# A change to a kernel

A Trainium2 kernel in raw Bass. Each change is traced through the code before it is run; then its result is given, and at the end why.

## The inputs

From the reference program:

~~~python
D_MODEL = 1024
BATCH = 1
SEQ = 1024
DEPTH = 1
D_MIX = 2 * D_MODEL
GLA_HEADS = 4
GLA_DV = D_MIX // 2
GLA_DK = GLA_DV // 2
GLA_HEAD_K = GLA_DK // GLA_HEADS
GLA_HEAD_V = GLA_DV // GLA_HEADS
GLA_GATE_RANK = 16
GLA_GATE_TAU = 16.0
GLA_CHUNK = 64
SSD_DINNER = D_MIX - GLA_DV
SSD_HEADDIM = 64
SSD_HEADS = SSD_DINNER // SSD_HEADDIM
SSD_GROUPS = 2
SSD_HPG = SSD_HEADS // SSD_GROUPS
SSD_STATE = 64
SSD_CONV = 4
SSD_CHUNK = 64
SSD_CONV_DIM = SSD_DINNER + 2 * SSD_GROUPS * SSD_STATE
IN_SIZES = (GLA_DK, GLA_DK, GLA_DV, GLA_DV, GLA_GATE_RANK, SSD_DINNER, SSD_CONV_DIM, SSD_HEADS)
D_IN_PROJ = GLA_DK * 2 + GLA_DV * 2 + GLA_GATE_RANK + SSD_DINNER + SSD_CONV_DIM + SSD_HEADS
MEM_LEN = 256
MEM_HEADS = 4
MEM_HEAD_DIM = D_MODEL // MEM_HEADS
PEER_HEADS = 8
PEER_N_KEYS = 128
PEER_EXPERTS = PEER_N_KEYS * PEER_N_KEYS
PEER_KEY_DIM = 128
PEER_HALF = PEER_KEY_DIM // 2
PEER_TOPK = 16
PEER_BLOCK = 64
DEEPNORM_ALPHA = (2.0 * DEPTH) ** 0.25
LN_EPS = 1e-5
~~~

The reference program's inputs, by name, type and shape:

~~~text
x: float32 [1, 1024, 1024]
mem: float32 [1, 256, 1024]
w_in: float32 [1, 1024, 5408]
gla_wg2: float32 [1, 16, 512]
gla_bg: float32 [1, 512]
gla_norm_g: float32 [1, 256]
ssd_conv_w: float32 [1, 4, 1280]
ssd_conv_b: float32 [1, 1280]
ssd_dt_bias: float32 [1, 16]
ssd_a_log: float32 [1, 16]
ssd_d: float32 [1, 16]
ssd_norm_g: float32 [1, 1024]
w_out: float32 [1, 2048, 1024]
ln1_g: float32 [1, 1024]
ln1_b: float32 [1, 1024]
ca_wq: float32 [1, 1024, 1024]
ca_wk: float32 [1, 1024, 1024]
ca_wv: float32 [1, 1024, 1024]
ca_wo: float32 [1, 1024, 1024]
ln2_g: float32 [1, 1024]
ln2_b: float32 [1, 1024]
peer_wq: float32 [1, 1024, 1024]
peer_keys: float32 [1, 2, 128, 64]
peer_u: float32 [1, 16384, 1024]
peer_v: float32 [1, 16384, 1024]
ln3_g: float32 [1, 1024]
ln3_b: float32 [1, 1024]
~~~

## The kernel

This version passes the check below. Parts that the changes do not touch are left out, as marked.

~~~python
from contextlib import ExitStack
import math
import concourse.bass as bass
from concourse import mybir
F32 = mybir.dt.float32
F32R = mybir.dt.float32r
U32 = mybir.dt.uint32
BF16 = mybir.dt.bfloat16
ALU = mybir.AluOpType
ACT = mybir.ActivationFunctionType
AX = mybir.AxisListType.X
P = 128
SEQ = 1024
D = 1024
TILES = SEQ // P
KC = D // P
MEM = 256
HEADS_CA = 4
MEM_SCALE = (D // HEADS_CA) ** -0.5
PHEADS = 8
NKEYS = 128
TOPK = 16
PICKS = PHEADS * TOPK
LAG = TOPK + 4
U_NEAR = 5
# ... lines 26 to 32 stand in the diff
FINAL = TOPK
ALPHA = 2.0 ** 0.25
LN_EPS = 1e-5
LEAST = -3.0e38
GLA_BLOCKS = 4
GATE_TAU = 16.0
Q_SCALE = P ** -0.5
RANK = 16
LOWS = 64
DT_ROW = 32
HEADS_SSD = 16
XBC_BLOCKS = 10
CONV = 4
KINDS = 6
LEVELS = 7
RMS_EPS = 1e-6
MIX_STEPS = 5
W_SOON = 10
BANDS = ((0, 2, 16), (2, 2, 8), (4, 4, 4), (8, 8, 2))
CELLS = sum(rows * width for _, rows, width in BANDS)
FIRST_HEADS = 3
CHUNKS = 40
GATES_CHUNK = 39
FRONT_STAGES = 58
FRONTS_AT = 20
SPAN = 45
STAGE_SLOTS = 45
CHUNK_SLOTS = 43
VALUES_AT = 1
KEEP_AT = STAGE_SLOTS + CHUNK_SLOTS + 1
STAGE_AT = {0: 0, 2: 1, 13: 10, 14: 11, 16: 13, 17: 14, 18: 15, 20: 16, 31: 25, 33: 26, 34: 27, 35: 28, 36: 29, 38: 30,
            40: 31, 51: 40, 53: 41, 54: 42, 56: 44, **{4 + q: 2 + q for q in range(8)}, **{22 + q: 17 + q for q in range(8)},
            **{42 + q: 32 + q for q in range(8)}}
GATHERED = 6
DENSE = TILES - GATHERED
DT = DENSE * P
KEPT = 6
HALF_KEYS = NKEYS // 2
TOKENS = 8
GROUPS = DT // TOKENS
GROUP_TICKS = GROUPS
HALF_TICKS = GROUP_TICKS + 2 * HALF_KEYS
SPREAD_PACE = 2
HALF_UNITS = SPREAD_PACE * GROUP_TICKS + 2 * HALF_KEYS
STREAM = 3
WEIGHED = 3
WT_STEPS = 3
NEAR_AT = 8
TAIL_STEPS = 4
def allocators(nc, ctx):
# ... lines 83 to 86 left out
    def sem(name):
        return ctx.enter_context(nc.semaphore(name))
# ... lines 89 to 99 left out
def shared_memory(nc, sb, sem):
    return dict(x_r=rounded(nc, "x_parts", [P, 2, KC, SEQ]), tables_r=rounded(nc, "tables_rounded", [P, 2 * KC * D]),
# ... lines 102 to 105 left out
                far=sb("far_rows", [P, U_RING - U_NEAR + V_RING - V_NEAR, D], F32), ident=sb("ident", [P, P], F32), wv_loaded=sem("wv_loaded"), wo_loaded=sem("wo_loaded"), h1_loaded=sem("h1_loaded"))
# ... lines 107 to 159 left out
        sb, psum, sem = allocators(nc, ctx)
# ... lines 161 to 593 left out
        sb, psum, sem = allocators(nc, ctx)
# ... lines 595 to 627 left out
        bank = [psum(f"mix_bank{i}", [P, D], F32) for i in range(4)]
# ... lines 629 to 1212 left out
def attend_and_retrieve(nc, a, h1_dram, h2_dram, out, shared, kept):
    with ExitStack() as ctx:
        sb, psum, sem = allocators(nc, ctx)
# ... lines 1216 to 1238 left out
        h2 = sb("h2", [P, 2, D], F32)
# ... lines 1240 to 1246 left out
        idx_v = sb("idx_v", [P, KEPT, PICKS], mybir.dt.int32)
        gates_v = sb("gates_v", [P, KEPT, PICKS], F32)
        idx = sb("idx", [P, KEPT, PICKS], mybir.dt.int32)
# ... lines 1250 to 1253 left out
        bidx = sb("bidx", [P, PHEADS, TOPK], U32)
        vidx_f = vidx[:, :, :].bitcast(F32)
        place_half = (vals[:, PHEADS:2 * PHEADS, :].rearrange("p h k -> p (h k)"), best[:, :, :].rearrange("p h k -> p (h k)"))
        gexp = bidx[:, :, :].bitcast(F32)
        gsum = sb("gsum", [P, PHEADS], F32)
        ginv = sb("ginv", [P, PHEADS], F32)
        negmax = sb("negmax", [P, HEADS_CA], F32)
        rowmax = sb("rowmax", [P, HEADS_CA], F32)
        psums = sb("prob_sums", [P, HEADS_CA], F32)
        pinv = sb("prob_inv", [P, HEADS_CA], F32)
        stats = sb("stats3", [P, 2, 2, 6], F32)
        moments = sb("moments3", [P, 2, 2], F32)
        std = sb("std3", [P, 2], F32)
        rstd = sb("rstd3", [P, 2], F32)
        acc = psum("acc", [P, D], F32)
        small = psum("small3", [P, D], F32)
        wide = psum("wide3", [P, 2 * D], F32)
        h2_near = wide[:, D:2 * D]
        picksT_near = wide[:, 0:3 * DT].rearrange("p (w t) -> p w t", w=3)
        chosen = tables[:, :, :, :].rearrange("p a k n -> p (a k n)").rearrange("p (i t) -> p i t", t=DT)
        dense_h2 = tables[:, 1, KC - DENSE:KC, :]
        stream = pwq[:, :, :].rearrange("p k n -> p (k n)")
        uT_ring = stream[:, 0:STREAM * D].rearrange("p (s k e) -> p s k e", s=STREAM, k=KC)
        vb_ring = stream[:, STREAM * D:2 * STREAM * D].rearrange("p (s n) -> p s n", s=STREAM)
        dense_hT = stream[:, 2 * STREAM * D:2 * STREAM * D + KC * DT].rearrange("p (k t) -> p k t", k=KC)
        hot2 = work[:, 0:2 * D].rearrange("p (s t i) -> p s t i", s=2, t=TOKENS)
        hot1 = work[:, 2 * D:3 * D].rearrange("p (s t i) -> p s t i", s=2, t=TOKENS)
        gelu_d = work[:, 3 * D:3 * D + WEIGHED * DT].rearrange("p (s t) -> p s t", s=WEIGHED)
        wT_h = work_r[:, 3 * D:3 * D + WEIGHED * DT].rearrange("p (s t) -> p s t", s=WEIGHED)
        wT_l = shared["tables_r"][:, :].rearrange("p (i t) -> p i t", t=DT)
        vb_h = ln_r[:, 0:2, :]
        vb_l = kept["pwq_r"][:, STREAM * D:2 * STREAM * D].rearrange("p (s n) -> p s n", s=STREAM)
        last_h2 = work[:, 0:2 * D].rearrange("p (e n) -> p e n", e=DENSE)
        final_rows = tables[:, :, :, :].rearrange("p a k n -> p (a k) n")
        final_spread = work[:, 2 * D:2 * D + FINAL * QUAD].rearrange("p (s n) -> p s n", s=FINAL)
        picksT = h1[:, 0:3 * DT].rearrange("p (w t) -> p w t", w=3)
        HALF_D = D // 2
        emptied = [x[:, 0:SIDE, :].rearrange("p k n -> p (k n)") for x in (idx_v, gates_v, idx)]
        emptied = [emptied[0].bitcast(F32), emptied[1], emptied[2].bitcast(F32), work[:, 2 * D + HALF_D:3 * D]]
        held = emptied[0:3] + [work[:, 3 * D:3 * D + HALF_D]]
        wqT_loaded, ln_loaded = sem("wqT_loaded"), sem("ln3_loaded")
        first_done, first_copied = sem("first_done"), sem("first_copied")
        GROUP_BLOCKS = D // MEM
        lower, upper = wide[:, 0:D], wide[:, D:2 * D]
        score_place = (acc, acc, acc, small, lower, acc, small, lower)
        value_place = (acc, small) * (KC // 2)
        VALUES_FREED = tuple(range(-1, KC - 1))
        HEADS, VALUES_TURNED, SCORES_A = 0, 2, 4
        QUERIES, KEY_SCORES, SCORES_B = 5, 6, 7
        SCORE_STEPS = (4, 7, 8, 9, 10, 11, 12, 13)
# ... lines 1304 to 1310 stand in the diff
        w_ready = sem("w_ready")
        diag_ready = sem("diag_ready")
        v_used = sem("v_used")
        acc_copied = sem("acc_copied")
        h2_stored, h2_loaded, h2_near_ready = sem("h2_stored"), sem("h2_loaded"), sem("h2_near_ready")
        dense_loaded, dense_turned, dense_ready = sem("dense_h2_loaded"), sem("dense_turned"), sem("dense_ready")
        picks_ready, picks_turned, picksT_ready = sem("picks_ready"), sem("picks_turned"), sem("picksT_ready")
        hot_step, hot_ready = sem("hot_step"), sem("hot_ready")
        chosen_made, chosen_ready = sem("chosen_made"), sem("chosen_ready")
        uT_landed = [sem(f"uT_landed{i}") for i in range(STREAM)]
        vb_landed = [sem(f"vb_landed{i}") for i in range(STREAM)]
        uT_used, vb_used = sem("uT_used"), sem("vb_used")
        gelu_d_done, wT_ready = sem("gelu_d_done"), sem("wT_ready")
        vb_h_ready, vb_l_ready = sem("vb_h_ready"), sem("vb_l_ready")
        last_loaded = sem("last_h2_loaded")
        y3_ready = sem("y3_ready")
        y3_stored = sem("y3_stored")
        var3_ready, std3_ready = sem("var3_ready"), sem("std3_ready")
        h1T_made, h1T_ready = sem("h1T_made"), sem("h1T_ready")
        att_made = sem("att_made")
        negmax_ready = sem("negmax_ready")
        probs_exp = sem("probs_exp")
        probs_ready = sem("probs_ready")
        pinv_ready = sem("pinv_ready")
        probsT_made, probsT_ready = sem("probsT_made"), sem("probsT_ready")
        ca_made = sem("ca_made")
        var2_ready, std2_ready = sem("var2_ready"), sem("std2_ready")
        h2_ready = sem("h2_ready")
        h2T_made, h2T_ready = sem("h2T_made"), sem("h2T_ready")
        pq_made, pq_ready = sem("pq_made"), sem("pq_ready")
        keyscores_made, keyscores_ready = sem("keyscores_made"), sem("keyscores_ready")
        gate_logits, gate_exp = sem("gate_logits"), sem("gate_exp")
        idx_ready, idx_v_ready, gates_ready = sem("idx_ready"), sem("idx_v_ready"), sem("gates_ready")
        gates_made = sem("gates_made")
        comb_ready = sem("comb_ready")
        front_step, pick_step = sem("front_step"), sem("pick_step")
        tail_step = sem("tail_step")
        part_kept, part_step = sem("part_kept"), sem("part_step")
        SLOTS = GATHERED * PICKS
        PICKS_AT = FRONTS_AT + (TILES - 2) * SPAN + STAGE_SLOTS + CHUNK_SLOTS + 1
        FROM_SBUF = 3
        TURN_AT = PICKS_AT - CHUNK_SLOTS // 2
        DENSE_AT = PICKS_AT + 2
        DENSE_END = SLOTS - 16
        FIRST_TICK = (SPREAD_PACE * GROUP_TICKS + 3) * (DENSE_END - DENSE_AT) // (2 * HALF_UNITS)
        NEAR_END = DENSE_AT + FIRST_TICK - 4
        def tiles(body, last):
            for t in range(GATHERED):
                body(t, t % 2)
            last(GATHERED, 0)
        def near(t, n):
            slot = PICKS * t + n
            return slot < NEAR_END and n >= (NEAR_AT if t > 0 else 0) or BACK_AT <= slot < BACK_END
        def begins(f):
            return FRONTS_AT + (f - 1) * SPAN
        def stages_at(slot):
            return [(f, n) for f in range(1, TILES) for n, at in sorted(STAGE_AT.items()) if at == slot - begins(f)]
        def chunks_at(slot):
            return [(f, c) for f in range(1, TILES) for c in range(CHUNKS)
                    if c * CHUNK_SLOTS // CHUNKS == slot - begins(f) - STAGE_SLOTS]
        def keeps_at(slot):
            return [(f, slot - begins(f) - KEEP_AT) for f in range(1, GATHERED)
                    if 0 <= slot - begins(f) - KEEP_AT < SIDE * SIDE // 2]
        def tick_slot(tick):
            b, r = tick // HALF_TICKS, tick % HALF_TICKS
            units = b * HALF_UNITS + SPREAD_PACE * min(r, GROUP_TICKS) + max(r - GROUP_TICKS, 0)
            return DENSE_AT + units * (DENSE_END - DENSE_AT) // (2 * HALF_UNITS)
        BACK_AT = tick_slot(HALF_TICKS) + NEAR_AT
        BACK_END = tick_slot(HALF_TICKS + GROUP_TICKS + 3) - 4
        def ticks_at(slot):
            return [tick for tick in range(2 * HALF_TICKS) if tick_slot(tick) == slot]
        def block_tick(i, late):
            b, j = i // HALF_KEYS, i % HALF_KEYS
            return b * HALF_TICKS + GROUP_TICKS + (j if j < 2 else 2 * j - 2) + late
        def split_tick(i):
            b, j = i // HALF_KEYS, i % HALF_KEYS
            return b * HALF_TICKS + GROUP_TICKS + min(2 * j + 1, HALF_KEYS - 2 + j)
        def split_at(tick):
            return [i for i in range(NKEYS) if split_tick(i) == tick]
        def final_place(g):
            return g - (SLOTS - FINAL)
        def u_row(g):
            at = g % U_RING
            return u_near[:, at, :] if at < U_NEAR else far[:, at - U_NEAR, :]
        def v_row(g):
            at = g % V_RING
            if final_place(g) >= 0:
# ... lines 1398 to 1404 stand in the diff
                return final_spread[:, final_place(g), :]
            return spread_near[:, at, :]
        def lagged(t, s, n):
            return (t, s, n - LAG) if n >= LAG else (t - 1, 1 - s, PICKS + n - LAG)
        with nc.Block() as block:
            @block.sync
            def _(sp):
                def next_h1(f):
                    sp.wait_ge(h2_ready, f)
                    if f >= 2:
                        sp.wait_ge(h2_stored, 16 * (f - 1))
                        sp.wait_ge(h2T_made, f)
                    sp.dma_start(h1[:, :], h1_dram[f]).then_inc(h1_loaded, 16)
                def store_h2(f):
                    sp.wait_ge(h2_ready, f + 1)
                    sp.dma_start(h2_dram[f], pre2).then_inc(h2_stored, 16)
                def load_h2(t):
                    sp.wait_ge(h2_stored, 16 * t)
                    if t >= 2:
                        sp.wait_ge(y3_stored, 16 * (t - 1))
                    sp.dma_start(h2[:, t % 2, :], h2_dram[t]).then_inc(h2_loaded, 16)
                def store_y3(t, turn, source):
                    sp.wait_ge(y3_ready, turn)
                    sp.dma_start(out[t], source).then_inc(y3_stored, 16)
                def load_uT(i):
                    if i == 0:
                        sp.wait_ge(pq_made, TILES)
                    if i >= STREAM:
                        sp.wait_ge(uT_used, i - STREAM + 1)
                    sp.dma_start(uT_ring[:, i % STREAM, :, :], peer_uT[i]).then_inc(uT_landed[i % STREAM], 16)
                def load_vb(i):
                    if i >= STREAM:
                        sp.wait_ge(vb_used, i - STREAM + 1)
                    sp.dma_start(vb_ring[:, i % STREAM, :], peer_v[i * NKEYS:(i + 1) * NKEYS, :]
                                 ).then_inc(vb_landed[i % STREAM], 16)
                def load_dense_h2():
                    sp.wait_ge(h2_stored, 16 * (TILES - 1))
                    sp.wait_ge(ca_made, TILES)
                    sp.dma_start(dense_h2, h2_dram[GATHERED:TILES].rearrange("e p n -> p e n")
                                 ).then_inc(dense_loaded, 16)
                def load_last_h2():
                    sp.wait_ge(chosen_made, 2 * GROUPS)
                    sp.dma_start(last_h2, h2_dram[GATHERED:TILES].rearrange("e p n -> p e n")
                                 ).then_inc(last_loaded, 16)
                for dst, source in ((iota[:, :], a["iota"]), (norm2, a["ln"][:, 0:2, :]), (keys[:, :], a["keysT"])):
                    sp.dma_start(dst, source).then_inc(consts_loaded, 16)
                sp.dma_start(wqT, a["wqT"]).then_inc(wqT_loaded, 16)
                sp.dma_start(pwq[:, :, :], a["peer_wq"]).then_inc(pwq_loaded, 16)
                next_h1(1)
                for slot in range(SLOTS):
# ... lines 1455 to 1460 left out
                            if f < TILES - 1:
                                next_h1(f + 1)
                            if f == 1:
                                load_h2(1)
                            if f == TILES - 1:
                                load_dense_h2()
                    t, n = slot // PICKS - 1, slot % PICKS
                    if t >= 0 and n == LAG + 8:
                        store_y3(t, t + 1, h2[:, t % 2, :])
                        if t + 2 < GATHERED:
                            load_h2(t + 2)
                    if slot == begins(TILES - 1) + STAGE_SLOTS:
                        for i in range(STREAM):
                            load_uT(i)
                            load_vb(i)
                    for i in range(STREAM, NKEYS):
                        if tick_slot(block_tick(i - STREAM, 1)) == slot:
                            load_uT(i)
                        if tick_slot(block_tick(i - STREAM, 5)) == slot:
                            load_vb(i)
                    if slot == tick_slot(HALF_TICKS + GROUP_TICKS + 8):
                        load_last_h2()
                for e in range(DENSE):
                    store_y3(GATHERED + e, GATHERED + e, last_h2[:, e, :])
                store_y3(GATHERED - 1, TILES, h2[:, (GATHERED - 1) % 2, :])
                sp.wait_ge(y3_stored, 16 * TILES)
            @block.gpsimd
            def _(pool):
                def gather_u(t, s, n):
                    g = PICKS * t + n
                    if t == 0 and n in (0, FIRST_HEADS * TOPK):
                        pool.wait_ge(idx_ready, 1 if n == 0 else 2)
                    elif n == 0:
                        pool.wait_ge(idx_ready, t + 2)
                    if g == U_NEAR + KEYS_ROW:
                        pool.wait_ge(first_done, VALUE_TABLE)
                    if g >= U_RING:
                        pool.wait_ge(dot_done, g - U_RING + 1)
                    pool.indirect_dma_start(out=u_row(g), out_offset=None, in_=peer_u,
                                            in_offset=bass.IndirectOffsetOnAxis(ap=idx[:, t % KEPT, n:n + 1], axis=0)
                                            ).then_inc(u_landed[g % U_RING], 16)
                def gather_v(t, s, n):
                    g = PICKS * t + n
                    if g == 0:
                        pool.wait_ge(first_done, VALUE_TABLE)
                    if t == 0 and n in (0, FIRST_HEADS * TOPK):
                        pool.wait_ge(idx_v_ready, 1 if n == 0 else 2)
                    elif n == 0:
                        pool.wait_ge(idx_v_ready, t + 2)
# ... lines 1510 to 1516 stand in the diff
                def body(t, s):
                    for n in range(PICKS):
                        gather_u(t, s, n)
                        if n >= LAG or t > 0:
                            gather_v(*lagged(t, s, n))
                def last(t, s):
                    for n in range(LAG):
                        gather_v(*lagged(t, s, n))
                tiles(body, last)
            @block.tensor
# ... lines 1527 to 1547 stand in the diff
                        last = pe.transpose(small[:, k * P:(k + 1) * P], source[:, k * P:(k + 1) * P], ident[:, :])
                    return last
                def front(f, s, n):
                    if n == 0:
                        pe.wait_ge(h1_loaded, 16 * (f + 1))
                        pe.wait_ge(keyscores_ready, f)
                        if f == 1:
                            pe.wait_ge(first_copied, FIRST_ALL)
                        to_T(h1).then_inc(h1T_made, 1)
                    if 4 <= n < 12:
                        q = n - 4
                        if q == 0:
                            pe.wait_ge(h1T_ready, f)
                            pe.wait_ge(keyscores_ready, f)
                        for k in range(2 * (q % 4), 2 * (q % 4) + 2):
                            c = q // 4
                            last = pe.matmul(wide[:, c * 512:(c + 1) * 512], hT[:, k, :],
                                             mem_scores_w[:, k, c * 512:(c + 1) * 512],
                                             start=(k == 0), stop=(k == KC - 1))
                        if q == 7:
                            last.then_inc(att_made, 1)
                    if n == 18:
                        if f > 0:
                            pe.wait_ge(probs_ready, f)
                        to_T(probs).then_inc(probsT_made, 1)
                    if 22 <= n < 30 and f > 0:
                        q = n - 22
                        if q == 0:
                            pe.wait_ge(probsT_ready, f + 1)
                        for k in range(2 * (q % 4), 2 * (q % 4) + 2):
                            c = q // 4
                            last = pe.matmul(wide[:, c * 512:(c + 1) * 512],
                                             hT[:, k, :],
                                             mem_values_w[:, k, c * 512:(c + 1) * 512],
                                             start=(k == 0), stop=(k == KC - 1))
                        if q == 7:
                            last.then_inc(ca_made, 1)
                    if n == 38:
                        pe.wait_ge(h2_ready, f + 1)
                        if f == 0:
                            pe.wait_ge(first_copied, SCORES_A)
                        to_T(h2[:, 0, :] if f == 0 else pre2).then_inc(h2T_made, 1)
                    if 42 <= n < 50:
                        q = n - 42
                        if q == 0:
                            pe.wait_ge(h2T_ready, f + 1)
                            pe.wait_ge(pwq_loaded, 16)
                        for k in range(KC):
                            last = pe.matmul(small[:, q * P:(q + 1) * P], pwq[:, k, q * P:(q + 1) * P],
                                             hT[:, k, :], start=(k == 0), stop=(k == KC - 1))
# ... lines 1598 to 1683 left out
                def first_heads():
                    pe.wait_ge(probsT_ready, 1)
                    for c in range(KC):
                        h = c // per_head
                        for m in range(MEM // P):
                            last = pe.matmul(acc[:, c * P:(c + 1) * P], values[:, m, c * P:(c + 1) * P],
# ... lines 1690 to 1700 left out
                def turn_values(g):
                    for b in range(GROUP_BLOCKS):
                        c = g * GROUP_BLOCKS + b
                        for m in range(MEM // P):
                            at = b * MEM + m * P
                            last = pe.transpose((acc, small)[g][:, at:at + P], values[:, m, c * P:(c + 1) * P], ident[:, :])
# ... lines 1707 to 1752 left out
                pick_queries((4, 5, 6, 7, 3)).then_inc(pq_made, 1)
                score_table(1, SCORES_A + 1)
                pe.wait_ge(pq_ready, 1)
                pe.wait_ge(first_copied, KEY_SCORES + 1)
                key_scores(range(FIRST_HEADS, PHEADS), (wide, small)).then_inc(keyscores_made, 1)
                score_table(2, SCORES_B + 1)
                pe.wait_ge(keyscores_ready, 1)
                score_table(3, KEY_SCORES + 1)
                score_table(4, KEY_SCORES + 1)
                score_table(5, SCORES_B + 2)
                score_table(6, SCORES_B + 3)
                score_table(7, SCORES_B + 4)
                pe.wait_ge(first_copied, VALUE_TABLE)
                def body(t, s):
                    for n in range(PICKS):
                        if n >= LAG or t > 0:
                            combine(*lagged(t, s, n))
                        slot = PICKS * t + n
                        for f, stage in stages_at(slot):
                            front(f, f % 2, stage)
                        if VALUES_AT <= slot < VALUES_AT + KC:
                            value_table(slot - VALUES_AT)
                        if slot == TURN_AT:
                            turn_dense()
                        if slot == PICKS_AT:
                            turn_picks()
                        for tick in ticks_at(slot):
                            dense(tick)
                def last(t, s):
                    for n in range(LAG):
                        combine(*lagged(t, s, n))
                tiles(body, last)
            @block.scalar
            def _(act):
                def gelus(t, h):
                    act.wait_ge(dot_done, PICKS * t + TOPK * (h + 1))
                    if PHEADS * t + h >= 2:
                        act.wait_ge(w_ready, PHEADS * t + h - 1)
                    for r in range(SIDE):
                        for c in range(SIDE):
                            last = act.activation(
                                gelu_v[r * QUAD:(r + 1) * QUAD, h % 2, :].rearrange("p (b c) -> p b c", c=SIDE)[:, :, c],
                                act_u[c * QUAD:(c + 1) * QUAD, h % 2, :].rearrange("p (b r) -> p b r", r=SIDE)[:, :, r],
                                ACT.Gelu)
                    last.then_inc(gelu_done, 1)
                def spread(t, s, n):
                    h, j = n // TOPK, n % TOPK
                    if j == 0:
                        act.wait_ge(w_ready, PHEADS * t + h + 1)
                    g = PICKS * t + n
# ... lines 1803 to 1809 stand in the diff
                    if n == 2:
                        act.wait_ge(h1T_made, f)
                        act.activation(turned, small[:, :],
                                       ACT.Copy).then_inc(h1T_ready, 1)
                    if n == 14:
                        act.wait_ge(negmax_ready, f)
                        for h in range(HEADS_CA):
                            last = act.activation(probs[:, h * MEM:(h + 1) * MEM], wide[:, h * MEM:(h + 1) * MEM],
                                                  ACT.Exp, bias=negmax[:, h:h + 1], scale=MEM_SCALE,
                                                  accum_out=psums[:, h:h + 1])
                        last.then_inc(probs_exp, 1)
                    if n == 17:
                        act.wait_ge(pinv_ready, f)
                        for h in range(HEADS_CA):
                            at = probs[:, h * MEM:(h + 1) * MEM]
                            last = act.activation(at, at, ACT.Copy, scale=pinv[:, h:h + 1])
                        last.then_inc(probs_ready, 1)
                    if n == 20:
                        act.wait_ge(probsT_made, f + 1)
                        act.activation(turned, small[:, :], ACT.Copy).then_inc(probsT_ready, 1)
                    if n == 33:
                        act.wait_ge(var2_ready, f + 1)
                        act.activation(std[:, 0:1], moments[:, 0, 1:2], ACT.Sqrt,
                                       bias=eps[:, :]).then_inc(std2_ready, 1)
                    if n == 40:
                        act.wait_ge(h2T_made, f + 1)
                        act.activation(turned, small[:, :],
                                       ACT.Copy).then_inc(h2T_ready, 1)
                    if n == 51:
                        act.wait_ge(pq_made, f + 1)
                        act.activation(probs, small[:, :],
                                       ACT.Copy).then_inc(pq_ready, 1)
                    if n == 56:
                        act.wait_ge(keyscores_made, f + 1)
                        if f > 0:
                            act.wait_ge(idx_ready, f + 1)
                        for c, half in enumerate((wide[:, 0:D], small[:, :])):
                            last = act.activation(scores[:, c * D:(c + 1) * D], half, ACT.Copy)
                        last.then_inc(keyscores_ready, 1)
                def bring_near(t):
                    act.wait_ge(dot_done, PICKS * t)
                    act.wait_ge(h2_loaded, 16 * t)
                    act.activation(h2_near, h2[:, t % 2, :], ACT.Copy).then_inc(h2_near_ready, 1)
                def gate_exps(hs, turn):
                    act.wait_ge(gate_logits, turn)
                    act.activation(gexp[:, hs[0]:hs[-1] + 1, :], gexp[:, hs[0]:hs[-1] + 1, :],
                                   ACT.Exp).then_inc(gate_exp, 1)
                def keep(f, n):
                    pairs = [(i // SIDE, i % SIDE) for i in (2 * n, 2 * n + 1)]
                    at = f % KEPT
# ... lines 1860 to 1862 left out
                    for to, source in ((idx_v[:, at, :], idx[:, at, :]),
                                       (gates_v[:, at, :], gexp.rearrange("p h k -> p (h k)"))):
                        for r, c in pairs:
                            last = act.activation(
                                to[r * QUAD:(r + 1) * QUAD, :].rearrange("p (b c) -> p b c", c=SIDE)[:, :, c],
                                source[c * QUAD:(c + 1) * QUAD, :].rearrange("p (b r) -> p b r", r=SIDE)[:, :, r],
                                ACT.Copy)
                            if (r, c) == (SIDE - 1, SIDE - 1):
# ... lines 1871 to 1880 left out
                def empty_wide(t):
# ... lines 1882 to 1888 left out
                    act.activation(h2_near, h2[:, t % 2, :], ACT.Copy).then_inc(h2_near_ready, 1)
# ... lines 1890 to 1940 left out
                for half in range(2):
                    at = slice(half * D // 2, (half + 1) * D // 2)
                    copy_first(heads[:, at], acc[:, at], HEADS + half)
                copy_first(shared["arena3"][:, 0:D], acc[:, :], VALUES_TURNED)
# ... lines 1945 to 1956 left out
                act.activation(h2_near, h2[:, 0, :], ACT.Copy).then_inc(h2_near_ready, 1)
# ... lines 1958 to 1969 left out
                def body(t, s):
                    for n in range(PICKS):
# ... lines 1972 to 1983 left out
                        slot = PICKS * t + n
# ... lines 1985 to 2011 left out
            def _(dve):
                def dot(t, s, n):
                    g = PICKS * t + n
# ... lines 2015 to 2020 left out
                    against = h2_near if near(t, n) else h2[:, s, :]
# ... lines 2022 to 2025 left out
                def weigh(t, s, h):
# ... lines 2027 to 2029 left out
                    if PHEADS * t + h >= 2:
                        dve.wait_ge(diag_ready, PICKS * t + TOPK * (h - 1))
# ... lines 2032 to 2048 left out
                def norm3_a(turn, y3, total, done, count, parts=()):
                    at = TAIL_STEPS * (turn - 1)
                    dve.wait_ge(done, count)
                    dve.scalar_tensor_tensor(y3, y3, ALPHA, total, ALU.mult, ALU.add).then_inc(acc_copied, 1)
                    dve.wait_ge(acc_copied, turn)
                    if parts:
                        dve.wait_ge(part_kept, 2)
                        for n, part in enumerate(parts):
                            half = y3[:, n * HALF_D:(n + 1) * HALF_D]
                            last = dve.tensor_tensor(half, half, part, ALU.add)
                        last.then_inc(part_step, 1)
                        dve.wait_ge(part_step, turn - GATHERED + 1)
                    norm_stats(y3, 1, tail_step, at + 1).then_inc(var3_ready, 1)
# ... lines 2062 to 2070 left out
                def front(f, s, n):
# ... lines 2072 to 2096 left out
                    if n == 36:
                        dve.tensor_tensor(h2[:, 0, :] if f == 0 else pre2, pre2, gain[:, 1, :],
                                          ALU.add).then_inc(h2_ready, 1)
                def regroup(to, source):
                    for r in range(SIDE):
                        for c in range(SIDE):
                            last = dve.tensor_copy(
                                to[r * QUAD:(r + 1) * QUAD, :].rearrange("p (b c) -> p b c", c=SIDE)[:, :, c],
                                source[c * QUAD:(c + 1) * QUAD, :].rearrange("p (b r) -> p b r", r=SIDE)[:, :, r])
# ... lines 2106 to 2265 left out
                    def names(first, n):
                        return iota[:, first:first + n].unsqueeze(1).to_broadcast([P, TOKENS, n])
                    dve.tensor_tensor(hot1[:, q % 2, :, :], names(b * HALF_KEYS, HALF_KEYS), per_token(0, HALF_KEYS),
                                      ALU.is_equal).then_inc(hot_step, 1)
                    dve.tensor_tensor(hot2[:, q % 2, :, :], names(0, NKEYS), per_token(1, NKEYS), ALU.is_equal)
                    dve.wait_ge(hot_step, turn + 1)
                    dve.tensor_tensor(hot1[:, q % 2, :, :], hot1[:, q % 2, :, :], per_token(2, HALF_KEYS),
                                      ALU.mult).then_inc(hot_ready, 1)
                def dense_weigh(i):
                    dve.wait_ge(gelu_d_done, i + 1)
                    dve.wait_ge(chosen_ready, GROUPS * (i // HALF_KEYS + 1))
                    at = chosen[:, i % HALF_KEYS, :]
                    dve.tensor_tensor(at, at, gelu_d[:, i % WEIGHED, :], ALU.mult).then_inc(wT_ready, 1)
                    dve.wait_ge(wT_ready, WT_STEPS * i + 1)
                    dve.tensor_copy(wT_h[:, i % WEIGHED, :], at).then_inc(wT_ready, 1)
                    dve.wait_ge(wT_ready, WT_STEPS * i + 2)
                    dve.tensor_tensor(wT_l[:, i % HALF_KEYS, :], at, wT_h[:, i % WEIGHED, :].bitcast(F32),
                                      ALU.subtract).then_inc(wT_ready, 1)
                def dense_low(i):
                    dve.wait_ge(vb_h_ready, i + 1)
                    dve.tensor_tensor(vb_l[:, i % STREAM, :], vb_ring[:, i % STREAM, :], vb_h[:, i % 2, :].bitcast(F32),
                                      ALU.subtract).then_inc(vb_l_ready, 1)
                def dense(tick):
                    b, r = tick // HALF_TICKS, tick % HALF_TICKS
                    if r < GROUP_TICKS:
                        hots(b, r)
                    at, base = r - GROUP_TICKS, b * HALF_KEYS
                    if at in (2, 3):
                        dense_weigh(base + at - 2)
                    elif at >= 4 and at % 2 == 0 and at <= 2 * HALF_KEYS - 2:
                        dense_weigh(base + at // 2)
                    for i in split_at(tick - 1):
                        dense_low(i)
                dve.memset(eps[:, :], LN_EPS).then_inc(consts_loaded, 1)
                for c in range(SIDE):
                    rows = slice(c * QUAD, (c + 1) * QUAD)
                    dve.tensor_copy(comb[rows, :], ident[rows, rows]).then_inc(comb_ready, 1)
                for n in range(18, FRONT_STAGES):
                    if n == 34:
                        dve.wait_ge(consts_loaded, 49)
                    front(0, 0, n)
                for c in range(CHUNKS):
                    top_picks(0, c, range(FIRST_HEADS), 1)
                def body(t, s):
                    for n in range(PICKS):
                        dot(t, s, n)
                        if t == 0 and 1 <= n <= CHUNKS:
                            top_picks(0, n - 1, range(FIRST_HEADS, PHEADS), 2)
                        if n % TOPK == 2 and n > TOPK:
                            weigh(t, s, n // TOPK - 1)
# ... lines 2316 to 2322 stand in the diff
                        for f, stage in stages_at(slot):
                            front(f, f % 2, stage)
                        for f, c in chunks_at(slot):
                            top_picks(f, c, range(PHEADS), f + 2)
                        for tick in ticks_at(slot):
                            dense(tick)
                        for e in range(DENSE):
                            if slot == DENSE_END + 2 + 5 * e:
                                if e == 0:
                                    dve.wait_ge(last_loaded, 16)
                                norm3_a(GATHERED + e, last_h2[:, e, :], wide[:, e * D:(e + 1) * D], vb_used, NKEYS,
                                        emptied[2 * e:2 * e + 2])
                            if slot == DENSE_END + 4 + 5 * e:
# ... lines 2336 to 2342 stand in the diff
    scanT = nc.dram_tensor("scanT_dram", (2 * GLA_BLOCKS + XBC_BLOCKS + GLA_BLOCKS, P, SEQ), F32).ap()
    nat = nc.dram_tensor("nat_dram", (3, TILES, P, D), F32).ap()
    csT = nc.dram_tensor("csT_dram", (TILES * HEADS_SSD, P), F32).ap()
    h1 = nc.dram_tensor("h1_dram", (TILES, P, D), F32).ap()
    h2 = nc.dram_tensor("h2_dram", (TILES, P, D), F32).ap()
    with ExitStack() as ctx:
        sb, psum, sem = allocators(nc, ctx)
        shared = shared_memory(nc, sb, sem)
        with ExitStack() as inner:
            scalars = inner.enter_context(nc.sbuf_tensor("scalars", [P, TILES, KINDS, HEADS_SSD], F32))
            masks = [inner.enter_context(nc.sbuf_tensor(name, shape, BF16))
                     for name, shape in (("level_mask", [P, LEVELS + 1, P]), ("tri16", [P, P]))]
            first_stage_done = project_inputs(nc, a, scanT, nat, csT, scalars, masks, shared)
            mix_tokens(nc, a, scanT, nat, csT, scalars, masks, h1, shared, first_stage_done)
        attend_and_retrieve(nc, a, h1, h2, out, shared, retrieval_constants(nc, sb, sem))
def kernel(**inputs):
    import numpy as np
    import concourse.bacc as _bacc
    from concourse import mybir as _mybir
    from concourse.bass_utils import run_bass_kernel_spmd as _run
    x = {k: np.asarray(v) for k, v in inputs.items()}
    def chunks(w):
        return w.reshape(-1, P, w.shape[-1]).transpose(1, 0, 2)
    def rows(*v):
        return np.broadcast_to(np.stack(v)[None], (P, len(v), v[0].shape[-1]))
    def columns(v):
        return v.reshape(-1, P).T
    w_in = x["w_in"][0]
    q0, k0, v0, r0, g0, z0, c0, t0 = 0, 512, 1024, 2048, 3072, 3088, 4112, 5392
    w_tr = np.concatenate([w_in[:, q0:v0], w_in[:, c0:t0]], 1)
    w_nat = np.concatenate([w_in[:, v0:g0], w_in[:, z0:c0]], 1)
    w_low = np.zeros((D, LOWS), w_in.dtype)
    w_low[:, 0:RANK] = w_in[:, g0:g0 + RANK]
    w_low[:, DT_ROW:DT_ROW + HEADS_SSD] = w_in[:, t0:t0 + HEADS_SSD]
    u = np.arange(P)
    masks = [((u[None] >> lv) % 2 == 1) & ((u[:, None] >> lv) == (u[None] >> lv) - 1) for lv in range(LEVELS)]
    masks.append(u[:, None] == u[None])
    firsts, pair = [], 0
    for _, count, width in BANDS:
        firsts += [pair + width * i for i in range(count)]
        pair += count * width
    import ml_dtypes
    given = {
        "x": x["x"].reshape(TILES, P, D),
        "xT": chunks(x["x"][0].T),
        "w_low": chunks(w_low),
        "w_tr": np.stack([chunks(w_tr[:, i:i + P]) for i in range(0, w_tr.shape[1], P)]),
        "w_nat": np.stack([chunks(w_nat[:, i:i + 512]) for i in range(0, w_nat.shape[1], 512)]),
        "wg2": x["gla_wg2"][0],
        "small_cols": np.concatenate([columns(x["gla_bg"][0]),
# ... lines 2393 to 2422 left out
~~~

## The check

Each version is built for the chip and then run in the instruction-level simulator with its race detector on. The run must end, and the outputs must be finite and agree with the reference within bounds. A version can fail by a data race, a semaphore race, a deadlock, NaN or inf, wrong values, a read of memory that it has not written, or a refusal by the build. The simulator fills memory that was never written with NaN and refuses most reads of bytes that still belong to an earlier tile.

## Change 1, to the kernel above

~~~diff
--- before.py
+++ after.py
@@ -26,7 +26,8 @@
 U_RING = 8
 V_NEAR = 8
 V_RING = 8
-V_QUADS = 2
+V_PAIRS = 4
+PAIR = 2
 KEYS_ROW = 2
 QUAD = 32
 SIDE = 4
@@ -1304,7 +1305,7 @@
         VALUE_TABLE = 14
         FIRST_ALL = VALUE_TABLE + KC
         u_landed = [sem(f"u_landed{i}") for i in range(U_RING)]
-        v_landed = [sem(f"v_landed{i}") for i in range(V_QUADS)]
+        v_landed = [sem(f"v_landed{i}") for i in range(V_PAIRS)]
         final_landed = [sem(f"final_landed{i}") for i in range(FINAL // SIDE)]
         dot_done = sem("dot_done")
         gelu_done = sem("gelu_done")
@@ -1398,7 +1399,7 @@
                 return final_rows[:, final_place(g), :]
             return v_near[:, at, :]
         def v_signal(g):
-            return final_landed[final_place(g) // SIDE] if final_place(g) >= 0 else v_landed[g // SIDE % V_QUADS]
+            return final_landed[final_place(g) // SIDE] if final_place(g) >= 0 else v_landed[g // PAIR % V_PAIRS]
         def spread_row(g):
             at = g % V_RING
             if final_place(g) >= 0:
@@ -1510,7 +1511,7 @@
                     if final_place(g) == 0:
                         pool.wait_ge(vb_used, NKEYS)
                     elif V_RING <= g < SLOTS - FINAL:
-                        pool.wait_ge(v_used, (g - V_RING) // SIDE + 1)
+                        pool.wait_ge(v_used, (g - V_RING) // PAIR + 1)
                     pool.indirect_dma_start(out=v_row(g), out_offset=None, in_=peer_v,
                                             in_offset=bass.IndirectOffsetOnAxis(ap=idx_v[:, t % KEPT, n:n + 1], axis=0)
                                             ).then_inc(v_signal(g), 16)
@@ -1527,21 +1528,21 @@
             def _(pe):
                 def combine(t, s, n):
                     g = PICKS * t + n
-                    if n % SIDE < SIDE - 1:
+                    if n % PAIR < PAIR - 1:
                         return
                     pe.wait_ge(diag_ready, g + 1)
-                    if n == SIDE - 1 and t > 0:
+                    if n == PAIR - 1 and t > 0:
                         pe.wait_ge(acc_copied, t)
                     if final_place(g) >= 0:
                         pe.wait_ge(final_landed[final_place(g) // SIDE], 16 * SIDE)
                     else:
-                        pe.wait_ge(v_landed[g // SIDE % V_QUADS], 16 * SIDE * (g // SIDE // V_QUADS + 1))
+                        pe.wait_ge(v_landed[g // PAIR % V_PAIRS], 16 * PAIR * (g // PAIR // V_PAIRS + 1))
                     for half in range(2):
-                        for c in range(SIDE):
-                            at = g - SIDE + 1 + c
+                        for at in range(g - PAIR + 1, g + 1):
+                            c = at % SIDE
                             last = pe.matmul(acc[c * QUAD:(c + 1) * QUAD, half * 512:(half + 1) * 512],
                                              spread_row(at), v_row(at)[:, half * 512:(half + 1) * 512],
-                                             start=(n == SIDE - 1), stop=(n == PICKS - 1))
+                                             start=(n < SIDE), stop=(n >= PICKS - SIDE))
                     last.then_inc(v_used, 1)
                 def to_T(source):
                     for k in range(KC):
@@ -1803,7 +1804,7 @@
                     if g == 0:
                         act.wait_ge(comb_ready, SIDE)
                     if V_RING <= g < SLOTS - FINAL:
-                        act.wait_ge(v_used, (g - V_RING) // SIDE + 1)
+                        act.wait_ge(v_used, (g - V_RING) // PAIR + 1)
                     act.activation(spread_row(g), comb[:, :], ACT.Copy,
                                    scale=w_v[:, h % 2, j:j + 1]).then_inc(diag_ready, 1)
                 def front(f, s, n):
@@ -2316,7 +2317,7 @@
                         elif n == 2 and t > 0:
                             weigh(t - 1, 1 - s, PHEADS - 1)
                         if n == LAG and t > 0:
-                            norm3_a(t, h2[:, 1 - s, :], acc[:, :], v_used, PICKS // SIDE * t)
+                            norm3_a(t, h2[:, 1 - s, :], acc[:, :], v_used, PICKS // PAIR * t)
                         if n == LAG + 4 and t > 0:
                             norm3_b(t, h2[:, 1 - s, :])
                         slot = PICKS * t + n
@@ -2336,7 +2337,7 @@
                                 norm3_b(GATHERED + e, last_h2[:, e, :])
                 def last(t, s):
                     weigh(t - 1, 1 - s, PHEADS - 1)
-                    norm3_a(TILES, h2[:, 1 - s, :], acc[:, :], v_used, PICKS // SIDE * t)
+                    norm3_a(TILES, h2[:, 1 - s, :], acc[:, :], v_used, PICKS // PAIR * t)
                     norm3_b(TILES, h2[:, 1 - s, :])
                 tiles(body, last)
 def program(nc, a, out):
~~~

### Trace

1. The hunks in order.
 - Constants: `V_QUADS = 2` becomes `V_PAIRS = 4`, `PAIR = 2`.
 - `v_landed`: four semaphores in place of two.
 - `v_signal`: index `g // PAIR % V_PAIRS`.
 - `gather_v`: threshold on `v_used` is `(g - V_RING) // PAIR + 1`.
 - `combine`: runs on every odd n, two rows each; new landing count, start and stop flags for `acc`.
 - `spread`: the same new `v_used` threshold.
 - `norm3_a` calls in `body` and `last`: `PICKS // PAIR * t`.

2. Landing counts. Rows 0,1 signal v_landed[0], rows 2,3 v_landed[1], 4,5 [2], 6,7 [3], 8,9 [0] again. `combine` at g=1 waits 16*2*(0//4+1)=32 on [0]. At g=9, 9//2=4, so it waits 64 on [0]. At g=751, 751//2=375: index 3, 375//4=93, wait 32*94=3008. Pairs with index 3 run 3,7,...,375, which are 94 pairs. The count agrees.

3. Can two pairs be in flight on one semaphore, so that partial increments meet the wait? The Trainium skill's DMA page warns of exactly that: only the full 16 per transfer means landed. Rows 8 and 9 are issued after `pool.wait_ge(v_used, ...)` with (8-8)//2+1=1 and (9-8)//2+1=1. The first v_used comes from the combine of rows 0,1, which itself waited for 32 on [0]. Thus only one pair is ever in flight per semaphore, and both its DMAs are needed for the full count.

4. Reuse of the ring rows. Row g writes the slot of g-8. For g=10 the wait is 2, the pair (2,3). For g=751 it is 743//2+1=372, whose pair is (742,743). `last.then_inc(v_used, 1)` is on the last of four matmuls (2 halves × 2 rows); the skill's TensorE page says that matmuls complete in program order, so all reads of both rows are over. `spread_near` uses the same ring and the same threshold in `spread`, so its overwrite is covered too.

5. The accumulation flags. At n=1, at = g-1, g, c = 0, 1; start is (1<4), true. At n=3, c = 2, 3, start true. At n=5, c = 0, 1, start false. Since PICKS is a multiple of 4, at % SIDE equals n % 4 in every tile. Does the second start at n=3 clear the sums from n=1? The PSUM page states that a first matmul clears the bank only on the 32-partition quadrants that it writes. c=2,3 write partitions 64–127, c=0,1 wrote 0–63. No partial sum is lost. Each quadrant and half gets start once per tile. Stop: n=125 closes c=0,1 and n=127 closes c=2,3; 124 and up is the right set.

6. The first write of `acc` in a tile. For t>0 the wait on `acc_copied` moved from n=3 to n=1 together with the first write, so no matmul precedes it. For tile 0, `acc` also serves `value_table` in slots 1 to 8, being copied out afterwards. Could combine(0,·,1), now at slot 21 instead of 23, overtake those copies? In slot 20 = begins(1), STAGE_AT[0]=0 gives `front(1, 1, 0)`, which holds `pe.wait_ge(first_copied, FIRST_ALL)`, FIRST_ALL = 14+8 = 22, the value table's whole count. Combine at slot 20 has n=0 and returns at `n % PAIR < PAIR - 1`. So PE passes that wait one slot before the first matmul into `acc`. The margin shrinks to one slot but holds.

7. Reading `acc`. `norm3_a(t)` waits 64*t. At t=1 the increments from tile 0 are n=1,3,...,127, 64 in number. `last` has t=6: 384 = 768/2. Between the 64t-th increment and the read, the next combine on PE waits for acc_copied t, so DVE does not read beside a PE write, and no bank collision arises.

8. The final rows, g from 752. `gather_v` skips the v_used wait, `final_landed` still counts four. Combine at g=753 waits final_landed[0] ≥ 64, which needs gathers 754 and 755. Is that a cycle? In `last` the combines are only the last 20, and rows 752 to 767 lie in it. Pool's remaining gathers 754, 755 have no wait but the earlier `vb_used`; nothing there needs combine 753. The wait is longer than necessary, yet satisfiable. Repeated waiting by the second pair is already met.

9. Deadlock elsewhere. PE now stalls at slots ≡ 1 mod 4 as well. combine of g at slot g+20 needs diag_ready g+1: `spread` of row g waits w_ready of its head, done by `weigh` at DVE slot 16(h+1)+2, at most g+18. It also needs gather_v(g), which follows gather_u(g+20), needing dot_done g+13, an earlier DVE slot. At a tile's start PE slot LAG+1 needs DVE's `norm3_a` at n=LAG, which needs v_used from PE slots up to LAG-1. No edge goes back to a later PE slot. The wait thresholds for Pool and ACT are at most as strict as before: g=8 formerly needed rows 0–3, now 0–1. ACT's loop body is left out, but stage starts are 45 slots apart, so all residues of slot mod 4 already met such a combine order for odd slots ≡ 3.

10. Left-out lines. Other uses of `v_used` or `V_QUADS` there cannot be seen. The one visible buffer that might depend on them is `emptied`, over idx_v tiles 0–3. The second dense half begins near slot 566, when ACT's spread has reached row about 546 and waited for row 538's pair, beyond 511, so those gathers are over by ACT's own order if `spread` runs at its lag. Two more semaphores are small against the 256 on the core, of which some are reserved.

11. Weighing. The riskiest access is the first `acc` write at slot 21, closed by the `first_copied` wait at slot 20; next the split start flags, closed by the quadrant rule. No fault is found in the printed lines; a pass is forecast, with the remaining doubt in the unseen uses of v_used.

Verdict before the run: it passes the check (chance of passing: 88 in 100).

### Result

The version passed the check. It also gave the right result on a Trainium2 chip.

## Why change 1 passed

A near version failed with a data race:

~~~text
PsumBankConflict: PSUM bank conflict (core 0): DVE READ(acc) and the earlier PE WRITE(acc) both use PSUM bank 0, partitions 0-31, and nothing orders them: the earlier instruction is PE instruction #4094 and engine DVE is only synchronized with PE instructions through #4061.
Prior Instruction I-12978 :  PE Matmult wait:S[v_landed2]>=512 out=[dt.float32@acc_set:[[1024, 32], [1, 512]]] in=[dt.float32@arena2_set+4096:[[8320, 128], [1, 512]], dt.float32@arena_set+10368:[[10768, 128], [1, 32]]] start_tensor_calc=False stop_tensor_calc=True tile_size=(128, 32) tile_position=(0, 0) 
[cut]
~~~

From that version to this one:

~~~diff
--- before.py
+++ after.py
@@ -1535,5 +1535,5 @@
                         pe.wait_ge(acc_copied, t)
                     if final_place(g) >= 0:
-                        pe.wait_ge(final_landed[final_place(g) // SIDE], 16 * PAIR * (g % SIDE // PAIR + 1))
+                        pe.wait_ge(final_landed[final_place(g) // SIDE], 16 * SIDE)
                     else:
                         pe.wait_ge(v_landed[g // PAIR % V_PAIRS], 16 * PAIR * (g // PAIR // V_PAIRS + 1))
@@ -2318,5 +2318,5 @@
                             weigh(t - 1, 1 - s, PHEADS - 1)
                         if n == LAG and t > 0:
-                            norm3_a(t, h2[:, 1 - s, :], acc[:, :], v_used, PICKS // SIDE * t)
+                            norm3_a(t, h2[:, 1 - s, :], acc[:, :], v_used, PICKS // PAIR * t)
                         if n == LAG + 4 and t > 0:
                             norm3_b(t, h2[:, 1 - s, :])
@@ -2338,5 +2338,5 @@
                 def last(t, s):
                     weigh(t - 1, 1 - s, PHEADS - 1)
-                    norm3_a(TILES, h2[:, 1 - s, :], acc[:, :], v_used, PICKS // SIDE * t)
+                    norm3_a(TILES, h2[:, 1 - s, :], acc[:, :], v_used, PICKS // PAIR * t)
                     norm3_b(TILES, h2[:, 1 - s, :])
                 tiles(body, last)
~~~

The easiest place to break was DVE's read of `acc`. `last.then_inc(v_used, 1)` now fires once per pair: 64 times per tile instead of 32. `dve.wait_ge(done, count)` in `norm3_a` is met by the whole tile only with `PICKS // PAIR * t`: 64 at t = 1, 384 at t = 6 in `last`.

The near version kept `PICKS // SIDE * t`. Its 32 is reached at t = 1 after rows 62 and 63, half of tile 0. The message names DVE's read of `acc` and PE #4094, with DVE synchronized only through #4061. The wait `S[v_landed2]>=512` gives 512 / 32 = 16, so pair 62, rows 124 and 125; the output on partitions 0-31 in bank 0 is row 124, half 0, which agrees with the stop flag. Nothing ordered that write with the read. The rule comes from the message, and the PSUM page states the same bank × quadrant collision.

The split start flags hold by the PSUM page: a start clears only the written quadrants, so n = 3 (partitions 64-127) leaves the sums of n = 1 (0-63).

The near version's `final_landed` wait of 32, shared by four DMAs, is a separate weakness; no run shows it failing.

The trace in hindsight. Step 7 decided it: 64 at t = 1, 384 at t = 6, and `acc_copied` holding back the next tile's writes. Steps 2 to 6 recount correctly.

Step 8 is false in "The wait is longer than necessary": `final_landed[0]` collects rows 752 to 755, all allowed in flight at once, so 32 can be filled by parts of several DMAs (the DMA page's warning). All 64 are needed before row 753 is safe to read.

Step 6 takes 22 as the value table's whole count, though the `first_copied` lines are left out. The end of step 9 and step 10 rest on left-out ACT and `part_kept` lines. The passing run settles those doubts for the checker, and the correct chip result agrees.

To carry over. When a semaphore's increment moves to a finer grain, recompute every threshold on it, including those of a distant reader on another engine. Where several DMAs in flight share one semaphore, wait for their full sum.
